# A change to a kernel

A Trainium2 kernel in raw Bass. Each change is traced through the code before it is run; then its result is given, and at the end why.

## The inputs

From the reference program:

~~~python
D_MODEL = 2048
BATCH = 1
SEQ = 256
DEPTH = 1
DEC_BATCH = 8
DEC_SEQ = 4
PAST_LEN = 2048
PAGE_SIZE = 128
HG_HEADS = 16
HG_DK = 128
HG_DV = 128
HG_CHUNK = 32
GDN_QK_HEADS = 16
GDN_V_HEADS = 32
GDN_DK = 128
GDN_DV = 128
GDN_CHUNK = 64
CONV_W = 4
D_FF = 4 * D_MODEL
NORM_EPS = 1e-6
HG_W = HG_HEADS * HG_DK
HG_VW = HG_HEADS * HG_DV
GDN_QK_W = GDN_QK_HEADS * GDN_DK
GDN_V_W = GDN_V_HEADS * GDN_DV
CONV_CH = 2 * GDN_QK_W + GDN_V_W
GDN_SCALE = GDN_DK ** -0.5
IN_SPLITS = (HG_W, HG_W, HG_VW, HG_VW, GDN_QK_W, GDN_QK_W, GDN_V_W, GDN_V_W, GDN_V_HEADS, GDN_V_HEADS, D_MODEL, D_MODEL)
N_IN = 4 * HG_W + 2 * GDN_QK_W + 2 * GDN_V_W + 2 * GDN_V_HEADS + 2 * D_MODEL
kernel_name = "hybrid_hgrn2_gdn_decoder_step"
_drawn_inputs = setup_inputs
def setup_inputs(seed: int = 0) -> dict:
    key = jax.random.key(seed)
    ks = jax.random.split(key, 24)
    f32 = jnp.float32
    def nrm(k, shape, scale):
        return jax.random.normal(k, shape, f32) * scale
    dt = jnp.exp(jax.random.uniform(ks[14], (DEPTH, GDN_V_HEADS), f32, math.log(1e-3), math.log(1e-1)))
    return {
        "x_prompt": nrm(ks[0], (BATCH, SEQ, D_MODEL), 1.0),
        "x_sample": nrm(ks[1], (DEC_BATCH, DEC_SEQ, D_MODEL), 1.0),
        "state_hgrn": nrm(ks[2], (DEPTH, DEC_BATCH, HG_HEADS, HG_DK, HG_DV), 0.5),
        "state_gdn": nrm(ks[3], (DEPTH, DEC_BATCH, GDN_V_HEADS, GDN_DK, GDN_DV), 0.1),
        "cache_conv": nrm(ks[4], (DEPTH, DEC_BATCH, CONV_W - 1, CONV_CH), 1.0),
        "c_prompt": nrm(ks[5], (BATCH, D_MODEL), 1.0),
        "c_sample": nrm(ks[6], (DEC_BATCH, D_MODEL), 1.0),
        "lb_logits": nrm(ks[7], (DEPTH + 1, HG_W), 0.1),
        "w_ada": nrm(ks[8], (DEPTH, D_MODEL, 6 * D_MODEL), 0.5 * D_MODEL ** -0.5),
        "b_ada": nrm(ks[9], (DEPTH, 6 * D_MODEL), 0.02),
        "norm_g": 1.0 + nrm(ks[10], (DEPTH, 4, D_MODEL), 0.02),
        "w_in": nrm(ks[11], (DEPTH, D_MODEL, N_IN), D_MODEL ** -0.5),
        "conv_w": nrm(ks[12], (DEPTH, CONV_W, CONV_CH), CONV_W ** -0.5),
        "A_log": jnp.log(jax.random.uniform(ks[13], (DEPTH, GDN_V_HEADS), f32, 1.0, 16.0)),
        "dt_bias": dt + jnp.log(-jnp.expm1(-dt)),
        "hg_norm_g": 1.0 + nrm(ks[15], (DEPTH, HG_DV), 0.02),
        "gdn_norm_g": 1.0 + nrm(ks[16], (DEPTH, GDN_DV), 0.02),
        "w_out_hg": nrm(ks[17], (DEPTH, HG_VW, D_MODEL), HG_VW ** -0.5),
        "w_out_gdn": nrm(ks[18], (DEPTH, GDN_V_W, D_MODEL), GDN_V_W ** -0.5),
        "w_o": nrm(ks[19], (DEPTH, D_MODEL, D_MODEL), D_MODEL ** -0.5),
        "w_up": nrm(ks[20], (DEPTH, D_MODEL, D_FF), D_MODEL ** -0.5),
        "w_down": nrm(ks[21], (DEPTH, D_FF, D_MODEL), D_FF ** -0.5),
    }
def setup_inputs(seed=0):
    import zlib
    import numpy as np
    out = dict(_drawn_inputs(seed))
    spreads = {}
    factors = {}
    for name, (base, spread) in spreads.items():
        noise = np.random.default_rng([zlib.crc32(name.encode()), seed]).standard_normal(out[name].shape)
        drawn = base * np.exp(spread * noise) if base else spread * noise
        out[name] = jnp.asarray(drawn.astype(out[name].dtype))
    for name, factor in factors.items():
        out[name] = (out[name] * factor).astype(out[name].dtype)
    return out
~~~

## The kernel

This version passes the check below. Parts that the changes do not touch are left out, as marked.

~~~python
from contextlib import ExitStack
import concourse.bass as bass
from concourse import mybir
F32 = mybir.dt.float32
F32R = mybir.dt.float32r
ALU = mybir.AluOpType
ACT = mybir.ActivationFunctionType
TABLE_SET = "natural_log_exp_and_others"
P = 128
RAW = 8
SPLIT = 4
PK = 4
# ... lines 13 to 40 left out
EARLIER = 16
# ... lines 42 to 46 left out
class At:
    def __init__(self, slab, n=0, slabs=0, before=0, mixed=False):
        self.slab0, self.n, self.slabs, self.mixed = slab, n, slabs, mixed
        self.piece0 = 4 * slab + before
        self.pieces = MIXED_PIECES if mixed else 4 * slabs
    def piece(self, k, q):
# ... lines 53 to 62 left out
    def slot(self, k, ring):
        return (self.piece0 + k) % ring
# ... lines 65 to 68 left out
    def drained(self, slab):
        return (self.slab0 + slab) // 2 + self.n * (self.slabs // 2)
def hybrid_layer(nc, x_prompt, x_sample, state_hgrn, state_gdn, cache_conv, c_prompt, c_sample, lb_logits,
# ... lines 72 to 74 left out
    TP, D = x_prompt.shape[1:]
    NB, TS = x_sample.shape[:2]
    NS = NB * TS
    T = TP + NS
    KT = D // P
    HH = state_hgrn.shape[2]
    GH = state_gdn.shape[2]
    GJ = GH // 2
    HC, GC = 32, 64
# ... lines 84 to 88 left out
    NC = 1 + NB
# ... lines 90 to 104 left out
    S_BG = 0
# ... lines 106 to 109 left out
    S_WA = S_GA1 + KT - 4
    S_G0 = S_WA + KT
    S_G1 = S_G0 + 6
    HALF = GJ // 2
    S_WB1 = S_G1 + 6 * HALF
# ... lines 115 to 118 left out
    S_WO = S_WB2 + KT
# ... lines 120 to 122 left out
    ADA_BLOCKS = 2 * D // AW
    MIXED = (S_WA, S_WB1, S_WB2, S_WO)
    MIXED_BLOCKS = KT // MIXED_SLABS
    def pos(slab, n=0, slabs=0, mixed=False):
        before = sum(16 * MIXED_BLOCKS for stage in MIXED if stage + KT <= slab)
        return At(slab, n, slabs, before, mixed)
    ADA_PARTS = 8 * ADA_BLOCKS
    ADA_LOADS = 16 * ADA_PARTS // (RAW // 2)
    with ExitStack() as ctx:
        def scoped(stack):
            def sb(name, shape, dt=F32):
                return stack.enter_context(nc.sbuf_tensor(name, shape, dt))
            return sb
        sb = scoped(ctx)
        sg = {n: ctx.enter_context(nc.semaphore(n)) for n in SIGNALS}
        sg.update({later: sg[earlier] for later, earlier in COUNTS_ON.items()})
        assert EARLIER == HH == KT
        raw_in = [ctx.enter_context(nc.semaphore(f"raw_in{i}")) for i in range(RAW // 2)]
# ... lines 141 to 145 left out
        ahi = sb("ahi", [P, KT, T], F32R)
        alo = sb("alo", [P, KT, T], F32R)
        ohi = sb("ohi", [P, KT, T], F32R)
        olo = sb("olo", [P, KT, T], F32R)
# ... lines 150 to 164 left out
        tab = sb("tab", [P, GH, 31])
        with ExitStack() as front:
# ... lines 167 to 177 left out
            with ExitStack() as part:
                sb = scoped(part)
                xtok = sb("xtok", [P, 2, D])
                xs = sb("xs", [P, D])
# ... lines 182 to 190 left out
                atmp = sb("atmp", [P, 2, T])
            with ExitStack() as part:
# ... lines 193 to 199 left out
                htok = sb("h_tok", [P, 4, P])
# ... lines 201 to 208 left out
        UW = 3 + TP + NB * (3 + TS)
        CW = UW - 3
        with ExitStack() as part:
            sb = scoped(part)
            gU = sb("g_U", [P, 4, UW])
            gca = sb("g_ca", [P, UW])
            gce = sb("g_ce", [P, UW])
            gC = sb("g_C", [P, 4, T])
            gz = sb("g_z", [P, 2, T])
            gcc = sb("g_cc", [P, 4, P])
            gtail = sb("g_tail", [P, 4, 27])
            gtq = sb("g_tq", [P, 3, P])
            gtk = sb("g_tk", [P, 3, P])
            gbv = sb("g_bv", [P, 3, 2, P])
            gbek = sb("g_bek", [P, 3, 2, P])
            gkl = sb("g_kl", [P, 2, 2, 2, P])
            gkls = sb("g_kls", [P, 2, P])
            gqp = sb("g_qp", [P, 3, 2, P])
# ... lines 227 to 232 left out
            gA = sb("g_A", [P, 4, P])
# ... lines 234 to 239 left out
            gats = sb("g_ats", [P, 2, NS])
# ... lines 241 to 243 left out
            gUs = sb("g_Us", [P, 2, NS])
# ... lines 245 to 249 left out
            gvns = sb("g_vns", [P, 2, P])
            with ExitStack() as rows_out:
                gto = scoped(rows_out)("g_to", [27, 4, P])
            gvX = sb("g_vX", [P, NB, P])
# ... lines 254 to 260 left out
            gss = sb("g_ss", [P, 3, 3, 2])
        with ExitStack() as part:
# ... lines 263 to 271 left out
            with ExitStack() as merged:
                sb = scoped(merged)
                mhi = sb("mhi", [P, KT, T], F32R)
                mlo = sb("mlo", [P, KT, T], F32R)
# ... lines 276 to 278 left out
        block = ctx.enter_context(nc.Block())
        def halves(ap):
            return ap[:, 0:TP], ap[:, TP:T].rearrange("p (b t) -> p b t", t=TS)
        def loop(eng, body, slab, slabs, count, apart=0):
            for n in range(apart):
                body(pos(slab, n, slabs), n)
            with eng.Fori(apart, count) as n:
                body(pos(slab, n, slabs), n)
        def mixed_loop(eng, body, slab, apart=0):
            for n in range(apart):
# ... lines 289 to 295 stand in the diff
        def repeat(eng, body, count):
            body(0)
            with eng.Fori(1, count) as n:
# ... lines 299 to 302 left out
        @block.sync
        def _(sp):
            def ada(c, l):
                column = (c // 2 + (c % 2) * (KT // 4)) * AW
                if 8 * c + l >= 4:
                    sp.wait_ge(sg["ada_used"], 8 * c + l - 3)
# ... lines 309 to 324 left out
            sp.dma_start(xs[0:NS, :], x_sample.rearrange("b t d -> (b t) d")).then_inc(sg["x_in"], 16)
            for c in range(ADA_BLOCKS):
                for l in range(4 if c == 0 else 0, 8):
                    ada(c, l)
# ... lines 329 to 335 stand in the diff
                for h in range(2):
                    piece = at.piece(k, 2 * h)
                    pair_free(at, piece)
                    s = at.slot(piece, RAW)
                    k0 = row + 8 * h
                    sp.dma_start(raw[:, s:s + 2].rearrange("p a k c -> p (a k) c"),
                                 weights[:, bass.ds(k0, 8) if not isinstance(k0, int) else slice(k0, k0 + 8),
                                         bass.ds(col, P)]).then_inc(raw_in[s // 2], 16)
                    for i in at.ada_after(k, h)[::2]:
                        piece = at.ada_piece(k, h, i)
                        pair_free(at, piece)
                        s = at.slot(piece, RAW)
                        sp.dma_start(raw[:, s:s + 2].rearrange("p a k c -> p a (k c)"),
                                     wada[:, i:i + 2, bass.ds(block * AW, AW)]).then_inc(raw_in[s // 2], 16)
# ... lines 350 to 361 left out
            def mixed(weights, row):
                def body(at, n):
                    for k in range(MIXED_SLABS):
                        slab(at, k, weights, row, k * P + n * (MIXED_SLABS * P), mixed_block(at.slab0, n))
                return body
# ... lines 367 to 405 left out
            sp.wait_ge(sg["h_stored"], 32 * HH)
# ... lines 407 to 413 left out
        def _(pe):
# ... lines 415 to 431 left out
            def x_turn(group):
                pe.wait_ge(sg["x_scaled"], 1)
                pe.wait_ge(sg["vec_made"], 1)
                for j in range(4 * group, 4 * group + 4):
                    if group > 0:
                        pe.wait_ge(sg["a_tmp"], j - 3)
# ... lines 438 to 440 left out
                    turn(bank[:, TP:TP + P], xs[:, j * P:(j + 1) * P], ident[:, :]).then_inc(sg["x_turned"], 1)
            pe.wait_ge(sg["cs_made"], 1)
            for c in range(ADA_BLOCKS):
                if c > 1:
                    pe.wait_ge(sg["ada_rows"], c - 1)
                for l in range(8):
# ... lines 447 to 450 left out
                    last.then_inc(sg["ada_used"], 1)
# ... lines 452 to 457 left out
            def products(at, k, hi, lo, between=None, ready=None, block=None):
                bank = acc[at.bank(k)]
                pe.wait_ge(sg[f"acc_free{at.bank(k)}"], at.drained(k))
# ... lines 461 to 467 stand in the diff
                            between(8 * k + 2 * q + r // 2)
                        if block is not None and (k, q, r) == (MIXED_SLABS - 1, 3, 1):
                            pe.wait_ge(sg["ada_rows"], block + 1)
                        if block is not None and (k, q, r) == (MIXED_SLABS - 1, 3, 2):
                            mod_turn(at.slab0)
                        kt = PK * q + r
                        mm(bank[:, 0:T], whi[:, s, r, :], hi[:, kt, :], start=(kt == 0), stop=False, skip_group_check=True)
                        mm(bank[:, 0:T], whi[:, s, r, :], lo[:, kt, :], start=False, stop=False, skip_group_check=True)
                        last = mm(bank[:, 0:T], wlo[:, s, r, :], hi[:, kt, :], start=False, stop=(kt == KT - 1), skip_group_check=True)
                    last.then_inc(sg["piece_used"], 1)
                    if q % 2 == 1:
                        for i in at.ada_after(k, q // 2):
                            mod_product(at, at.ada_piece(k, q // 2, i), i)
            def mod_product(at, piece, kt):
                pe.wait_ge(sg["lo_made"], at.pieces_before(piece) + 1)
                s = at.slot(piece, SPLIT)
                mm(R[4][0:2 * NC, :], cs2[:, kt, :], whi[:, s].rearrange("p k c -> p (k c)"), start=(kt == 0), stop=False)
                mm(R[4][0:2 * NC, :], cs2[:, kt, :], wlo[:, s].rearrange("p k c -> p (k c)"), start=False,
                   stop=(kt == KT - 1)).then_inc(sg["piece_used"], 1)
            def mod_turn(slab):
# ... lines 488 to 497 stand in the diff
                    pe.wait_ge(sg["bg_made"], 1)
                    for a in range(3):
                        rows_ = P if a < 2 else NS
                        last = turn(R[4][0:rows_, 64 * a:64 * a + 64], bg[:, 0, a * P:a * P + rows_], ident[0:64, 0:64])
# ... lines 502 to 512 left out
            def hgrn_steps(s, n):
# ... lines 514 to 536 left out
                if s == 15:
# ... lines 538 to 541 left out
                    for a in range(2):
                        mm(R[7][:, a * P:(a + 1) * P], htok[:, 2 + a, :], hAT[:, a * P:(a + 1) * P], start=(a == 0), stop=False,
# ... lines 544 to 549 left out
                        last = mm(R[7][:, TP + b * TS:TP + (b + 1) * TS], hS0[:, b, :], hX[:, 2, TP + b * TS:TP + (b + 1) * TS],
                                  start=False, stop=(b == NB - 1), skip_group_check=True)
                    last.then_inc(sg["h_o"], 1)
# ... lines 553 to 559 stand in the diff
            pe.wait_ge(sg["cs_made"], 2)
            def hgrn_body(at, n):
                for k in range(4):
                    products(at, k, ahi, alo, lambda s: hgrn_steps(s, n))
            loop(pe, hgrn_body, S_H1, 4, HH - 1, apart=1)
            for k in range(4):
                products(pos(S_GA0), k, ahi, alo, lambda s: hgrn_steps(s, HH - 1))
            def plain(hi, lo):
# ... lines 568 to 572 left out
            pe.wait_ge(sg["h_ohi"], HH)
            pe.wait_ge(sg["h_olo"], HH)
# ... lines 575 to 597 left out
            def delta_second(s, n, halos):
# ... lines 599 to 723 left out
                if s in WS:
# ... lines 725 to 728 left out
                    rows_ = slice(0, GC if c == 2 else P)
# ... lines 730 to 752 left out
            pe.wait_ge(sg["h_rs"], HH)
            pe.wait_ge(sg["h_t1"], HH)
            pe.wait_ge(sg["h_new"], 8 * HH)
            pe.wait_ge(sg["h_step"], 8 * HH)
            pe.wait_ge(sg["g_zero"], 1)
            for k in range(6):
                products(pos(S_G0), k, ahi, alo, lambda s: delta_first(s, 0))
            def delta_body(first):
                def body(at, n):
                    def between(s):
                        delta_first(s, n + first + 1) if s < 40 else None
                        delta_second(s, n + first, n + first + 2)
                        delta_first(s, n + first + 1) if s >= 40 else None
                    for k in range(6):
# ... lines 767 to 775 stand in the diff
                products(pos(S_GB0), k, ahi, alo, lambda s: delta_second(s, GJ - 1, GJ))
            loop(pe, plain(ahi, alo), S_GB1, 2, (KT - 6) // 2)
# ... lines 778 to 785 stand in the diff
            sum_channels(1)
            pe.wait_ge(sg["w_xin"], 32)
            for j in range(KT):
# ... lines 789 to 791 left out
                turn(R[3 + j % 2][:, TP:T], xin[0:NS, 2, j * P:(j + 1) * P], ident[0:NS, 0:NS]).then_inc(sg["w_xturned"], 1)
            sum_channels(2)
            with pe.Fori(0, FG) as g:
# ... lines 795 to 806 stand in the diff
                    pe.wait_ge(sg["w_h"], KT + 2 * n + k + 1)
                    pe.wait_ge(sg["y_out"], 2 * n)
                    for a in range(2):
# ... lines 810 to 815 left out
        @block.scalar
        def _(act):
# ... lines 818 to 824 left out
            def ada_out(c):
                act.wait_ge(sg["ada_used"], 8 * c + 8)
                if c > 1:
                    act.wait_ge(sg["ada_turned"], c - 1)
                f(modrow[:, c % 2, :], acc[c % 2][0:NC, :], ACT.Copy).then_inc(sg["ada_rows"], 1)
            def a_out(group):
                for j in range(4 * group, 4 * group + 4):
                    act.wait_ge(sg["a_tmp"], j + 1)
                    f(ahi[:, j, :], atmp[:, j % 2, :], ACT.Copy).then_inc(sg["a_hi"], 1)
# ... lines 834 to 839 left out
            f(xjunk[0:NS, :], xs[0:NS, :], ACT.Square, accum_out=xss[0:NS, 0, 2:3]).then_inc(sg["pro_act"], 1)
# ... lines 841 to 845 left out
            f(cs2[:, :, 0:NC], cst[:, :, :], ACT.Copy).then_inc(sg["c_exp"], 1)
# ... lines 847 to 851 left out
            def split_hi(at, k):
                k += AHEAD
                s, r = at.slot(k, SPLIT), at.slot(k, RAW)
                act.wait_ge(raw_in[r // 2], ADA_LOADS + at.loads_done(k))
                act.wait_ge(sg["piece_used"], atleast0(at.pieces_before(k) - SPLIT + 1))
                f(whi[:, s], raw[:, r], ACT.Copy).then_inc(sg["hi_made"], 1)
            def slab_done(at, k):
                act.wait_ge(sg["piece_used"], at.slab_end(k))
            def mod_out(at, k, q):
                if at.mixed and (k, q) == (MIXED_SLABS - 1, 2):
                    act.wait_ge(sg["piece_used"], at.pieces_before(at.piece(k, q)))
                    f(mod_rows[at.slab0][:, 0:AW], R[4][0:2 * NC, :], ACT.Copy).then_inc(sg["ada_rows"], 1)
            def slab_hi(at, k):
                for q in range(4):
                    split_hi(at, at.piece(k, q))
                    mod_out(at, k, q)
                    if q % 2 == 1:
                        for i in at.ada_after(k, q // 2):
# ... lines 870 to 877 stand in the diff
                    f(bg[0:GH, 1, :], acc[0][0:GH, 0:T], ACT.Exp, scale=-1.0).then_inc(sg["beta_exp"], 1)
                if s == 3:
# ... lines 880 to 897 left out
            def hgrn_own(at, s, i):
                if s == 8:
                    slab_done(at, 0)
                    act.wait_ge(sg[f"acc_free{at.bank(1)}"], at.drained(1))
                    f(he[:, :], acc[at.bank(0)][:, 0:T], ACT.Exp, scale=-1.0).then_inc(sg["h_qexp"], 1)
                    sigmoid(he[:, :], he[:, :], (sg["h_qexp"], i + 1), (sg["h_qden"], i + 1), sg["h_qrec"])
                if s == 16:
                    slab_done(at, 1)
                    act.wait_ge(sg[f"acc_free{at.bank(0)}"], at.drained(0) + 1)
                    f(he[:, :], acc[at.bank(1)][:, 0:T], ACT.Exp,
                      scale=-1.0).then_inc(sg[f"acc_free{at.bank(1)}"], 1)
                    sigmoid(he[:, :], he[:, :], (sg[f"acc_free{at.bank(1)}"], at.drained(1) + 1), (sg["h_fden"], i + 1),
# ... lines 910 to 931 left out
            def hgrn_prev(s, n):
# ... lines 933 to 947 left out
                if s == 23:
                    act.wait_ge(sg["h_out"], n + 1)
                    f(ohi[:, n, :] if isinstance(n, int) else ohi[:, bass.ds(n, 1), :].squeeze(1), hof[:, :], ACT.Copy).then_inc(sg["h_ohi"], 1)
# ... lines 951 to 961 left out
            def gate(at, k, g, pairs):
# ... lines 963 to 967 left out
                sigmoid(pa[:, k % 2, :], pb[:, k % 2, :], (sg[f"acc_free{at.bank(k)}"], at.drained(k) + 1),
# ... lines 969 to 986 left out
            def delta_own(at, s, j):
# ... lines 988 to 1010 left out
                if s == 43:
                    act.wait_ge(sg["g_turned"], j + 1)
                    for a in range(3):
                        m = P if a < 2 else NS
                        for k in range(2):
                            last = f(gqT[0:m, 0:P], (R[2], R[3], R[5])[a][0:m, k * P:(k + 1) * P], ACT.Square,
                                     accum_out=gss[0:m, 0, a, k:k + 1]).then_inc(sg["g_ss"], 1)
                            act.wait_ge(sg["g_ss"], EARLIER + 6 * j + 2 * a + k + 1)
                    f(gss[:, 1], gss[:, 0], ACT.Ln, bias=eps[:, :]).then_inc(sg["g_ssln"], 1)
                    act.wait_ge(sg["g_ssln"], EARLIER + j + 1)
                    f(gss[:, 2], gss[:, 1], ACT.Exp, scale=-0.5).then_inc(sg["g_rs"], 1)
# ... lines 1022 to 1044 left out
            def delta_prev(s, n, slot):
# ... lines 1046 to 1078 left out
                if s == 17:
                    act.wait_ge(sg["g_vtt"], n + 1)
                    f(gvns[0:NS, :, :], R[5][0:NS, 0:2 * P].rearrange("p (e v) -> p e v", v=P), ACT.Copy).then_inc(sg["g_vns"], 1)
# ... lines 1082 to 1098 left out
                if s == 44:
                    act.wait_ge(sg["g_oss"], n + 1)
                    act.wait_ge(sg["g_olo"], n)
# ... lines 1102 to 1105 left out
                if s == 47:
                    act.wait_ge(sg["g_out"], EARLIER + n + 1)
                    f(ohi[:, bass.ds(2 * slot, 2), :] if not isinstance(slot, int) else ohi[:, 2 * slot:2 * slot + 2, :],
                      gn2[:, :, :], ACT.Copy).then_inc(sg["g_ohi"], 1)
# ... lines 1110 to 1116 left out
            act.wait_ge(sg["g_zero"], 1)
# ... lines 1118 to 1136 left out
            def both(at, n):
                for k in range(MIXED_SLABS):
                    slab_hi(at, k)
                    act.wait_ge(sg["t_s3"], MIXED_SLABS * n + k + 1)
                    f(block_of(mhi, 2 * n, k), tt[:, k % 2, :], ACT.Copy).then_inc(sg["m_hi"], 1)
            mixed_loop(act, both, S_WB2)
            def mixed(at, n):
                for k in range(MIXED_SLABS):
                    slab_hi(at, k)
                    slab_done(at, k)
                    act.wait_ge(sg["w_sum"], atleast0(MIXED_SLABS * n + k - 1))
                    f(block_of(mix, 2 * n, k), acc[at.bank(k)][:, 0:T], ACT.Copy)
                    f(tt[:, k % 2, :], acc[at.bank(k)][:, 0:T], ACT.Square).then_inc(sg[f"acc_free{at.bank(k)}"], 1)
# ... lines 1150 to 1164 left out
            with act.Fori(0, KT // 2) as n:
                for k in range(2):
                    act.wait_ge(sg["b_tmp"], EARLIER + 2 * n + k + 1)
                    f(block_of(ahi, n, k), tin[:, k, 1, :], ACT.Copy).then_inc(sg["b_hi"], 1)
            def up(g):
                with act.Fori(0, KT // 2) as n:
                    at = pos(S_FF, n + g * KT, 2)
                    for k in range(2):
# ... lines 1173 to 1177 left out
                        f(block_of(ohi, n, k), tu[:, k, :], ACT.Copy).then_inc(sg["f_hi"], 1)
# ... lines 1179 to 1184 left out
            with act.Fori(0, KT // 2) as n:
                at = pos(S_FF, n + FG * KT - KT // 2, 2)
                for k in range(2):
                    slab_hi(at, k)
                    act.wait_ge(sg[f"acc_free{at.bank(k)}"], at.drained(k) + 1)
# ... lines 1190 to 1199 left out
        @block.vector
        def _(dve):
            ts, tt_, stt, rec = nc.vector.tensor_scalar, nc.vector.tensor_tensor, nc.vector.scalar_tensor_tensor, nc.vector.reciprocal
            copy = nc.vector.tensor_copy
            MUL, ADD, SUB = ALU.mult, ALU.add, ALU.subtract
            steps = [0]
            def step(ins):
                steps[0] += 1
                ins.then_inc(sg["pro_dve"], 1)
# ... lines 1209 to 1223 stand in the diff
            l0, l1 = vec[:, 0, 4 * KT:5 * KT], vec[:, 0, 5 * KT:6 * KT]
            step(tt_(lbx[:, 4, :], l0, l1, ALU.max))
            step(tt_(lbx[:, 0, :], l0, lbx[:, 4, :], SUB))
            tt_(lbx[:, 1, :], l1, lbx[:, 4, :], SUB).then_inc(sg["lb_diff"], 1)
# ... lines 1228 to 1235 left out
            ts(xs[0:NS, :], xs[0:NS, :], xss[0:NS, 2, 2:3], None, MUL).then_inc(sg["x_scaled"], 1)
            dve.wait_ge(sg["c_exp"], 2)
            tt_(cs2[:, :, NC:2 * NC], cst[:, :, :], cs2[:, :, 0:NC].bitcast(F32), SUB).then_inc(sg["cs_made"], 1)
            def ada_add(c):
                j = 4 * (c // 2) + (c % 2) * KT
                dve.wait_ge(sg["ada_turned"], c + 1)
                tt_(mod1[:, j:j + 4, :], R[6 + c % 2][:, 0:4 * NC].rearrange("p (q v) -> p q v", v=NC),
                    vec[:, 1, j:j + 4].unsqueeze(2).to_broadcast([P, 4, NC]), ADD).then_inc(sg["ada_free"], 1)
# ... lines 1244 to 1251 left out
            def mods(j):
                return lambda part: mod1[:, j, 0:1] if part == 0 else mod1[:, j, 1:NC].unsqueeze(2).to_broadcast([P, NB, TS])
            def a_tiles(group):
                j0 = 4 * group
                m = mod1[:, KT + j0:KT + j0 + 4, :]
                step(ts(m, m, 1.0, None, ADD))
# ... lines 1258 to 1268 stand in the diff
                a_tiles(group)
            ada_add(ADA_BLOCKS - 2)
            def split_lo(at, k):
                k += AHEAD
                s, r = at.slot(k, SPLIT), at.slot(k, RAW)
                dve.wait_ge(sg["hi_made"], at.pieces_before(k) + 1)
                dve.wait_ge(sg["piece_used"], atleast0(at.pieces_before(k) - SPLIT + 1))
                tt_(wlo[:, s], raw[:, r], whi[:, s].bitcast(F32), SUB).then_inc(sg["lo_made"], 1)
# ... lines 1277 to 1282 left out
            def mod_add(at, n):
# ... lines 1284 to 1288 left out
                tt_(m, both_[:, :, 0, :], bias.unsqueeze(2).to_broadcast([P, 4, NC]), ADD).then_inc(sg["ada_free"], 1)
                dve.wait_ge(sg["ada_free"], 2 * b - ADA_BLOCKS + 1)
                tt_(m, m, both_[:, :, 1, :], ADD).then_inc(sg["ada_free"], 1)
            def mod_scaled(stage, j, g, plus_one):
                done = mixed_block(stage, MIXED_BLOCKS)
# ... lines 1294 to 1297 left out
                step(tt_(m, m, vec[:, 0, g * KT:(g + 1) * KT].unsqueeze(2).to_broadcast([P, KT, NC]), MUL))
            def drained(at, k):
                dve.wait_ge(sg[f"acc_free{at.bank(k)}"], at.drained(k) + 1)
            for k in range(AHEAD):
                split_lo(pos(S_BG), k - AHEAD)
# ... lines 1303 to 1308 stand in the diff
                last = nc.vector.memset(htoks[rows_, :, :], 0.0)
            last.then_inc(sg["tab_made"], 1)
            lo_, hi2 = slice(0, GH), slice(GH, 2 * GH)
            def bg_steps(s):
# ... lines 1313 to 1351 left out
                if s == 31:
                    copy(tab[:, :, 15:27], bgs[:, 192:576].rearrange("p (c h) -> p h c", h=GH)).then_inc(sg["tab_made"], 1)
# ... lines 1354 to 1362 left out
            def hgrn_own(at, s, i):
                if s == 9:
                    dve.wait_ge(sg["h_decayed_p"], i)
                    silu(at, 0, i, "q", hq[:, :])
                    copy(hsc[:, :], lbt[:, i, :] if isinstance(i, int) else lbt[:, bass.ds(i, 1), :].squeeze(1)).then_inc(sg["h_sc"], 1)
                if s == 17:
                    drained(at, 1)
# ... lines 1370 to 1392 left out
            def hgrn_prev(at, s, n):
# ... lines 1394 to 1399 left out
                if s == 10:
                    dve.wait_ge(sg["h_ds"], n + 1)
                    dve.wait_ge(sg["h_o"], n)
                    dve.wait_ge(sg["h_stored"], 32 * n)
# ... lines 1404 to 1416 left out
                if s == 21:
# ... lines 1418 to 1421 left out
                    dve.wait_ge(sg[f"acc_free{at.bank(1)}"], at.drained(1))
                    tt_(hof[:, :], ht1[:, :], hsg[:, :], MUL).then_inc(sg["h_out"], 1)
                if s == 24:
# ... lines 1425 to 1427 left out
                    tt_(o_, hof[:, :], h_.bitcast(F32), SUB).then_inc(sg["h_olo"], 1)
# ... lines 1429 to 1438 left out
            loop(dve, lambda at, n: hgrn(at, n + 1, n), S_H1, 4, HH - 1, apart=1)
            for s in range(33):
                if s % 2 == 0 and s < 32:
                    split_lo(pos(S_GA0), s // 2)
                hgrn_prev(pos(S_GA0), s, HH - 1)
            def only_lo(at, n):
                for k in range(2):
                    slab_lo(at, k)
            loop(dve, only_lo, S_GA1, 2, (KT - 4) // 2)
            def gated(at, n):
                for k in range(MIXED_SLABS):
                    slab_lo(at, k)
                    if k == MIXED_SLABS - 1:
                        mod_add(at, n)
                    m = 2 * n + k // 2
                    dve.wait_ge(sg[f"t_in{k % 2}"], 16 * m + 16)
                    dve.wait_ge(sg[f"t_stored{k % 2}"], 16 * (M_WA // 2 + m))
                    dve.wait_ge(sg["piece_used"], at.slab_end(k))
# ... lines 1457 to 1480 stand in the diff
                if s == 5:
                    dve.wait_ge(sg["g_halo_turned"], j + 1)
                    copy(sample_of(gU[:, :, :], 0)[:, :, :, 0:3], R[7][:, :].rearrange("p (c r) -> p c r", c=4)[:, :, 0:24].rearrange("p c (b s) -> p c b s", s=3)
                         ).then_inc(sg["g_halo"], 1)
                if s in (10, 18, 26, 34):
                    k = (s - 10) // 8
                    drained(at, k)
# ... lines 1488 to 1492 left out
                    ts(gca[:, 0:CW], gU[:, k, 0:CW], gcw[:, k, 0:1], None, MUL).then_inc(sg["g_part"], 1)
# ... lines 1494 to 1510 left out
                if s == 41:
# ... lines 1512 to 1514 left out
                    copy(gsc[:, :, :], head(tab, 2 * j, 2)).then_inc(sg["g_sc"], 1)
# ... lines 1516 to 1529 left out
                if s in (42, 48):
# ... lines 1531 to 1536 left out
                    drained(at, 4 + k)
# ... lines 1538 to 1543 left out
            def delta_prev(s, n, slot):
# ... lines 1545 to 1559 left out
                if s == 7:
                    dve.wait_ge(sg["g_l1"], EARLIER + n + 1)
                    tt_(gUi[:, :, :], ident[:, :].unsqueeze(1).to_broadcast([P, 4, P]), R[2][:, :].rearrange("p (q s) -> p q s", s=P), SUB)
                    tt_(gUs[0:NS, :, :], ident[0:NS, 0:NS].unsqueeze(1).to_broadcast([NS, 2, NS]),
                        R[4][0:NS, 0:2 * NS].rearrange("p (e s) -> p e s", s=NS), SUB).then_inc(sg["g_u1"], 1)
# ... lines 1565 to 1569 left out
                if s in UT:
# ... lines 1571 to 1577 left out
                    tt_(gUi[:, :, :], gUi[:, :, :], R[2][:, :].rearrange("p (q s) -> p q s", s=P), SUB).then_inc(sg["g_unew"], 1)
# ... lines 1579 to 1609 left out
                if s == 46:
                    dve.wait_ge(sg["g_ors"], n + 1)
                    dve.wait_ge(sg["g_ohi"], n)
# ... lines 1613 to 1617 left out
                if s == 47:
                    dve.wait_ge(sg["g_ohi"], n + 1)
                    tt_(head(olo, 2 * slot, 2), gn2[:, :, :], head(ohi, 2 * slot, 2).bitcast(F32), SUB).then_inc(sg["g_olo"], 1)
# ... lines 1621 to 1627 left out
            dve.wait_ge(sg["g_zero"], 1)
# ... lines 1629 to 1644 left out
            def both(at, n):
                for k in range(MIXED_SLABS):
# ... lines 1647 to 1653 left out
                    drained(at, k)
# ... lines 1655 to 1658 left out
                    tt_(block_of(mlo, 2 * n, k), tt[:, e, :], block_of(mhi, 2 * n, k).bitcast(F32), SUB).then_inc(sg["m_lo"], 1)
# ... lines 1660 to 1670 left out
            def mixed(at, n):
                for k in range(MIXED_SLABS):
                    slab_lo(at, k)
                    if k == MIXED_SLABS - 1:
                        mod_add(at, n)
                    drained(at, k)
                    add_square(MIXED_SLABS * n + k, k % 2)
# ... lines 1678 to 1705 left out
            def add_pair(before, n):
                for k in range(2):
                    dve.wait_ge(sg["w_hsq"], before - KT + 2 * n + k + 1)
# ... lines 1709 to 1714 left out
            def feed_lo(n):
                for k in range(2):
                    dve.wait_ge(sg["b_hi"], 2 * n + k + 1)
                    tt_(block_of(alo, n, k), tin[:, k, 1, :], block_of(ahi, n, k).bitcast(F32), SUB).then_inc(sg["b_lo"], 1)
            def feed_input(n):
# ... lines 1720 to 1722 left out
                if not (isinstance(n, int) and n == 0):
                    feed_lo(n - 1)
                    dve.wait_ge(sg["b_lo"], 2 * n)
# ... lines 1726 to 1739 left out
            def up(g):
                with dve.Fori(0, KT // 2) as n:
                    at = pos(S_FF, n + g * KT, 2)
                    for k in range(2):
                        slab_lo(at, k)
                        drained(at, k)
                        m = g * KT + 2 * n
                        dve.wait_ge(sg["f_lo"], EARLIER + m)
# ... lines 1748 to 1750 left out
                        tt_(block_of(olo, n, k), tu[:, k, :], block_of(ohi, n, k).bitcast(F32), SUB).then_inc(sg["f_lo"], 1)
            def down(at, n, k):
                slab_lo(at, k)
                dve.wait_ge(sg["piece_used"], at.slab_end(k))
                dve.wait_ge(sg[f"acc_free{at.bank(k)}"], at.drained(k))
# ... lines 1756 to 1789 left out
        def _(pool):
            pt, ps = nc.gpsimd.tensor_tensor, nc.gpsimd.tensor_scalar
            MUL, SUB = ALU.mult, ALU.subtract
# ... lines 1793 to 1848 left out
            def decayed(i):
# ... lines 1850 to 1852 left out
                pt(hX[:, 2, :], hq[:, :], hE[:, 2, :], MUL)
                pt(hX[:, 3, :], hk[:, :], hE[:, 3, :], MUL).then_inc(sg["h_decayed_p"], 1)
            def store(n):
                pool.wait_ge(sg["h_new"], 8 * (n + 1))
                out = hg_prompt[0, 0].rearrange("h d v -> d h v")
# ... lines 1858 to 1863 stand in the diff
            def hgrn(n):
                spread(n)
# ... lines 1866 to 1868 left out
            repeat(pool, hgrn, HH - 1)
            spread(HH - 1)
            store(HH - 1)
# ... lines 1872 to 1883 left out
            def load_gate(j, k):
                pool.dma_start(pa[:, k, :], scratch(gate_d, j)).then_inc(sg[f"t_in{k}"], 16)
# ... lines 1886 to 1891 stand in the diff
                    pool.wait_ge(sg[f"acc_free{at.bank(k)}"], at.drained(k))
                    save(merged_d, 2 * n - 2 + k, k)
                    load_gate(2 * n + k, k)
            for k in range(2):
                at = pos(S_WA + KT - 2)
                pool.wait_ge(sg[f"acc_free{at.bank(k)}"], at.drained(k) + 1)
# ... lines 1898 to 1921 left out
            def own(j):
# ... lines 1923 to 1945 left out
                scaled(gkls[0:NS], NS, 2, 8).then_inc(sg["g_tokd"], 1)
# ... lines 1947 to 1959 left out
            def prev(n, between=None, cache=False):
# ... lines 1961 to 1965 left out
                pt(gTs[:, :, :], ident[0:NS, 0:NS].unsqueeze(1).to_broadcast([NS, 2, NS]), glevs[:, 0], SUB).then_inc(sg["g_t1"], 1)
# ... lines 1967 to 1971 left out
                pt(gats[0:NS, :, :], gGRs[:, 1], gQKms[:, :].unsqueeze(1).to_broadcast([NS, 2, NS]), MUL).then_inc(sg["g_attn"], 1)
# ... lines 1973 to 1981 left out
                for e in range(2):
                    pt(gS0[:, e], gS0[:, e], gsc[:, e, 19:27].unsqueeze(2).to_broadcast([P, NB, P]), MUL).then_inc(sg["g_sdec"], 1)
# ... lines 1984 to 1999 left out
            pool.wait_ge(sg["g_zero"], 1)
# ... lines 2001 to 2013 left out
            with pool.Fori(0, KT // 2) as n:
                at = pos(S_WB1, n, 2)
                for k in range(2):
                    pool.wait_ge(sg[f"acc_free{at.bank(k)}"], at.drained(k) + 1)
# ... lines 2018 to 2036 left out
            pool.wait_ge(sg["g_olo"], GJ)
# ... lines 2038 to 2068 left out
~~~

## The check

Each version is built for the chip and then run in the instruction-level simulator with its race detector on. The run must end, and the outputs must be finite and agree with the reference within bounds. A version can fail by a data race, a semaphore race, a deadlock, NaN or inf, wrong values, a read of memory that it has not written, or a refusal by the build. The simulator fills memory that was never written with NaN and refuses most reads of bytes that still belong to an earlier tile.

## Change 1, to the kernel above

~~~diff
--- before.py
+++ after.py
@@ -289,7 +289,7 @@
                 body(pos(slab, n, MIXED_SLABS, True), n)
             with eng.Fori(apart, MIXED_BLOCKS) as n:
                 body(pos(slab, n, MIXED_SLABS, True), n)
-        mod_rows = {S_WA: htok[0:2 * NC].rearrange("p a c -> p (a c)"), S_WB1: gA[0:2 * NC].rearrange("p a c -> p (a c)"),
+        mod_rows = {S_WA: gC[0:2 * NC].rearrange("p a c -> p (a c)"), S_WB1: gA[0:2 * NC].rearrange("p a c -> p (a c)"),
                     S_WB2: ytok[0:2 * NC].rearrange("p k a c -> p (k a c)"), S_WO: ytok[0:2 * NC].rearrange("p k a c -> p (k a c)")}
         def mixed_block(slab, n):
             return ADA_BLOCKS + MIXED.index(slab) * MIXED_BLOCKS + n
@@ -329,7 +329,7 @@
             def pair_free(at, piece):
                 free = at.pieces_before(piece) - 6
                 if isinstance(free, int) and free <= 0:
-                    sp.wait_ge(sg["ada_used"], ADA_PARTS)
+                    sp.wait_ge(sg["ada_used"], ADA_PARTS - RAW // 2 + at.slot(piece, RAW) // 2 + 1)
                 else:
                     sp.wait_ge(sg["lo_made"], free)
             def slab(at, k, weights, row, col, block=None):
@@ -461,7 +461,8 @@
                 for q in range(4):
                     pe.wait_ge(sg["lo_made"], at.pieces_before(at.piece(k, q)) + 1)
                     if ready:
-                        pe.wait_ge(sg[ready], PK * q + PK)
+                        made, before, tiles = ready
+                        pe.wait_ge(sg[made], before + (PK * q + PK) // tiles)
                     s = at.slot(at.piece(k, q), SPLIT)
                     for r in range(PK):
                         if between and r % 2 == 0:
@@ -488,10 +489,10 @@
                 for q in range(4):
                     last = turn(R[7][:, 2 * q * NC:2 * (q + 1) * NC], mod_rows[slab][:, q * P:(q + 1) * P], ident[0:2 * NC, 0:2 * NC])
                 last.then_inc(sg["ada_turned"], 1)
-            def mixed(hi, lo):
+            def mixed(hi, lo, ready=None):
                 def body(at, n):
                     for k in range(MIXED_SLABS):
-                        products(at, k, hi, lo, block=mixed_block(at.slab0, n))
+                        products(at, k, hi, lo, ready=ready, block=mixed_block(at.slab0, n))
                 return body
             def bg_steps(s):
                 if s == 10:
@@ -553,7 +554,7 @@
                 if s == 19:
                     pe.wait_ge(sg["h_sq"], n + 1)
                     mm(R[4][:, 0:T], ones[:, :], hsq[:, :], start=True, stop=True).then_inc(sg["h_ss"], 1)
-            products(pos(S_BG), 0, ahi, alo, ready="a_lo")
+            products(pos(S_BG), 0, ahi, alo, ready=("a_lo", 0, 1))
             for k in range(4):
                 products(pos(S_H0), k, ahi, alo, bg_steps)
             pe.wait_ge(sg["chunk_exp"], 1)
@@ -767,9 +768,7 @@
                         products(at, k, ahi, alo, between)
                 return body
             loop(pe, delta_body(0), S_G1, 6, HALF, apart=1)
-            pe.wait_ge(sg["g_ohi"], HALF)
-            pe.wait_ge(sg["g_olo"], HALF)
-            mixed_loop(pe, mixed(ohi, olo), S_WB1)
+            mixed_loop(pe, mixed(ohi, olo, ready=("g_olo", 0, 2)), S_WB1)
             pe.wait_ge(sg["ada_free"], ADA_BLOCKS + 4 * MIXED_BLOCKS)
             loop(pe, delta_body(HALF), S_G2, 6, GJ - 1 - HALF)
             for k in range(6):
@@ -778,8 +777,7 @@
             pe.wait_ge(sg["g_ohi"], GJ)
             pe.wait_ge(sg["g_olo"], GJ)
             mixed_loop(pe, mixed(ohi, olo), S_WB2)
-            pe.wait_ge(sg["m_lo"], KT)
-            mixed_loop(pe, mixed(mhi, mlo), S_WO)
+            mixed_loop(pe, mixed(mhi, mlo, ready=("m_lo", 0, 1)), S_WO)
             def sum_channels(v):
                 pe.wait_ge(sg["w_sum"], v * KT)
                 mm(R[2][:, 0:T], ones[:, :], tsum[:, :], start=True, stop=True).then_inc(sg["w_ss"], 1)
@@ -795,12 +793,11 @@
                 with pe.Fori(0, KT // 2) as n:
                     at = pos(S_FF, n + g * KT, 2)
                     for k in range(2):
-                        products(at, k, ahi, alo, ready="b_lo")
+                        products(at, k, ahi, alo, ready=("b_lo", 0, 1))
                 with pe.Fori(0, KT // 2) as n:
                     at = pos(S_FF, n + g * KT + KT // 2, 2)
-                    pe.wait_ge(sg["f_lo"], EARLIER + g * KT + KT)
                     for k in range(2):
-                        products(at, k, ohi, olo)
+                        products(at, k, ohi, olo, ready=("f_lo", EARLIER + g * KT, 1))
             sum_channels(3)
             def result_turn(n):
                 for k in range(2):
@@ -870,8 +867,10 @@
                             split_hi(at, at.ada_piece(k, q // 2, i))
             for k in range(AHEAD):
                 split_hi(pos(S_BG), k - AHEAD)
+            split_hi(pos(S_BG), 0)
             a_out(ADA_BLOCKS // 2 - 1)
-            slab_hi(pos(S_BG), 0)
+            for k in range(1, 4):
+                split_hi(pos(S_BG), k)
             def bg_steps(s):
                 if s == 1:
                     slab_done(pos(S_BG), 0)
@@ -1209,15 +1208,15 @@
                 dve.wait_ge(sg["pro_dve"], steps[0])
             nc.vector.memset(rows[:, :, :], 0.0)
             nc.vector.memset(xss[:, :, :], 1.0).then_inc(sg["rows_zeroed"], 1)
-            nc.vector.memset(tab[:, :, :], 0.0)
-            for rows_ in (slice(NS, 2 * NS), slice(2 * NS, P)):
-                nc.vector.memset(xs[rows_, :], 0.0)
             dve.wait_ge(sg["c_exp"], 1)
             step(ts(ce[:, 1, :], ce[:, 0, :], 1.0, None, ADD))
             step(rec(ce[:, 2, :], ce[:, 1, :]))
             tt_(cst[:, :, 0], R[3][:, 0:KT], ce[:, 2, 0:KT], MUL)
             tt_(cst[:, :, 1:NC], R[3][:, P:2 * P].rearrange("p (b k) -> p k b", k=KT),
                 ce[:, 2, 16:16 + P].rearrange("p (b k) -> p k b", k=KT), MUL).then_inc(sg["cs_made"], 1)
+            nc.vector.memset(tab[:, :, :], 0.0)
+            for rows_ in (slice(NS, 2 * NS), slice(2 * NS, P)):
+                nc.vector.memset(xs[rows_, :], 0.0)
             dve.wait_ge(sg["vec_turned"], 1)
             copy(vec[:, :, :], R[2][:, :].rearrange("p (q c) -> p q c", c=P)).then_inc(sg["vec_made"], 1)
             dve.wait_ge(sg["vec_made"], 1)
@@ -1258,11 +1257,9 @@
                 step(tt_(m, m, vec[:, 0, j0:j0 + 4].unsqueeze(2).to_broadcast([P, 4, NC]), MUL))
                 for j in range(j0, j0 + 4):
                     dve.wait_ge(sg["x_turned"], j + 1)
-                    dve.wait_ge(sg["a_hi"], max(j - 1, 0))
+                    dve.wait_ge(sg["a_lo"], max(j - 1, 0))
                     steps[0] += 1
                     modulate(atmp[:, j % 2, :], R[2 + j % 4][:, 0:T], mods(KT + j), mods(j), ("pro_dve", steps[0]), "a_tmp")
-                    dve.wait_ge(sg["a_hi"], j + 1)
-                    tt_(alo[:, j, :], atmp[:, j % 2, :], ahi[:, j, :].bitcast(F32), SUB).then_inc(sg["a_lo"], 1)
             for group in range(ADA_BLOCKS // 2 - 1):
                 ada_add(2 * group)
                 ada_add(2 * group + 1)
@@ -1303,6 +1300,7 @@
             ada_add(ADA_BLOCKS - 1)
             a_tiles(ADA_BLOCKS // 2 - 1)
             slab_lo(pos(S_BG), 0)
+            dve.wait_ge(sg["a_lo"], KT)
             for rows_ in (slice(NS, 2 * NS), slice(2 * NS, P)):
                 nc.vector.memset(hiXs[rows_, :, :], 0.0)
                 nc.vector.memset(hAT[rows_, TP:T], 0.0)
@@ -1457,24 +1455,6 @@
                     tt_(pb[:, k % 2, :], acc[at.bank(k)][:, 0:T], pa[:, k % 2, :], MUL).then_inc(sg[f"acc_free{at.bank(k)}"], 1)
             mixed_loop(dve, gated, S_WA)
             mod_scaled(S_WA, 2, 1, False)
-            drained(pos(S_WA, KT // 2 - 1, 2), 0)
-            drained(pos(S_WA, KT // 2 - 1, 2), 1)
-            dve.wait_ge(sg["h_olo"], HH)
-            dve.wait_ge(sg["h_stored"], 32 * HH)
-            nc.vector.memset(gU[:, :, 0:3], 0.0)
-            for rows_ in (slice(NS, 2 * NS), slice(2 * NS, P)):
-                nc.vector.memset(gvX[rows_, :, :], 0.0)
-                nc.vector.memset(gkls[rows_, :, :], 0.0)
-                nc.vector.memset(gvns[rows_, :, :], 0.0)
-                nc.vector.memset(gats[rows_, :, :], 0.0)
-                nc.vector.memset(gUs[rows_, :, :], 0.0)
-                for t in (gtq, gtk):
-                    nc.vector.memset(t[rows_, 2, :], 0.0)
-                for t in (gqp, gbek, gbv):
-                    nc.vector.memset(t[rows_, 2, :, :], 0.0)
-            nc.vector.memset(gcc[:, :, :], 0.0)
-            nc.vector.memset(gkl[:, :, :, :, :], 0.0)
-            nc.vector.memset(gss[:, :, :, :], 1.0).then_inc(sg["g_zero"], 1)
             def head(t, i, size=1):
                 return t[:, i:i + size] if isinstance(i, int) else t[:, bass.ds(i, size)]
             def delta_own(at, s, j):
@@ -1858,6 +1838,10 @@
                 out = out[:, n, :] if isinstance(n, int) else out[:, bass.ds(n, 1), :].squeeze(1)
                 pool.dma_start(out, hS[:, NHC - 1, :]).then_inc(sg["h_stored"], 16)
                 pool.dma_start(head_of(hg_sample, n), hSn[:, :, :]).then_inc(sg["h_stored"], 16)
+            for j in range(KT):
+                pool.wait_ge(sg["a_hi"], j + 1)
+                pool.wait_ge(sg["a_tmp"], j + 1)
+                pt(alo[:, j, :], atmp[:, j % 2, :], ahi[:, j, :].bitcast(F32), SUB).then_inc(sg["a_lo"], 1)
             pool.wait_ge(sg["tab_made"], 1)
             load_state(0)
             decayed(0)
@@ -1886,6 +1870,22 @@
             for k in range(2):
                 pool.wait_ge(sg[f"acc_free{pos(S_WA).bank(k)}"], pos(S_WA).drained(k))
                 load_gate(k, k)
+            pool.wait_ge(sg["h_olo"], HH)
+            pool.wait_ge(sg["h_stored"], 32 * HH)
+            nc.gpsimd.memset(gU[:, :, 0:3], 0.0)
+            for rows_ in (slice(NS, 2 * NS), slice(2 * NS, P)):
+                nc.gpsimd.memset(gvX[rows_, :, :], 0.0)
+                nc.gpsimd.memset(gkls[rows_, :, :], 0.0)
+                nc.gpsimd.memset(gvns[rows_, :, :], 0.0)
+                nc.gpsimd.memset(gats[rows_, :, :], 0.0)
+                nc.gpsimd.memset(gUs[rows_, :, :], 0.0)
+                for t in (gtq, gtk):
+                    nc.gpsimd.memset(t[rows_, 2, :], 0.0)
+                for t in (gqp, gbek, gbv):
+                    nc.gpsimd.memset(t[rows_, 2, :, :], 0.0)
+            nc.gpsimd.memset(gcc[:, :, :], 0.0)
+            nc.gpsimd.memset(gkl[:, :, :, :, :], 0.0)
+            nc.gpsimd.memset(gss[:, :, :, :], 1.0).then_inc(sg["g_zero"], 1)
             with pool.Fori(1, KT // 2) as n:
                 at = pos(S_WA, n, 2)
                 for k in range(2):
~~~

### Trace

1. Hunks in order.
- `mod_rows[S_WA]`: `htok` becomes `gC` [P, 4, T].
- `pair_free`: the `ada_used` threshold now depends on the raw slot pair.
- `products`: `ready` becomes a triple; `mixed` forwards it; S_BG uses `("a_lo", 0, 1)`.
- S_WB1: the `g_ohi`/`g_olo` >= HALF waits become `("g_olo", 0, 2)`.
- S_WO: `m_lo` >= KT becomes per piece.
- S_FF: `b_lo` as a triple; `f_lo` becomes per piece.
- ACT: `split_hi(S_BG, 0)` moves ahead of `a_out`.
- DVE: the memsets of `tab` and `xs` move after `cs_made`.
- DVE `a_tiles`: waits on `a_lo`, and the `alo` subtraction is removed; `a_lo` >= KT is added before the `hiXs`/`hAT` memsets.
- The `g_zero` block moves from DVE to POOL; the `alo` subtraction moves to POOL.

Constants: KT = 16, T = 288, NS = 32, NC = 9, GJ = 16, HALF = 8. `mod_turn` turns four slices of 128, so AW = 512, ADA_BLOCKS = 8, ADA_PARTS = 64.

2. `pair_free`. `free = pieces_before - 6 <= 0` covers even pieces 0, 2, 4, 6, slots 0, 2, 4, 6. The threshold is 64 - 4 + slot//2 + 1, giving 61, 62, 63, 64. Is the pair free then? `ada` waits `8*c + l - 3`, a ring of 4, so load i takes pair i % 4 if the ring starts at pair 0: loads 60 to 63 take pairs 0 to 3 and are consumed at counts 61 to 64. The numbers match. The slot expression of `ada` is in left-out lines.

3. PE `ready` waits.
- `a_lo`, `b_lo`: 4, 8, 12, 16, the same as before.
- `g_olo` with tiles 2: 2, 4, 6, 8. Each increment covers `head(olo, 2 * slot, 2)`, so q = 0 (kt 0..3) needs 2 and q = 3 needs 8 = HALF. The dropped `g_ohi` wait is carried by `dve.wait_ge(sg["g_ohi"], n + 1)` ahead of the subtraction that increments `g_olo`.
- `m_lo`: 4 to 16, one per block; the subtraction reads `mhi`, and its wait on `m_hi` is in left-out lines.
- `f_lo`: g = 0 gives 20, 24, 28, 32, and the old value was 16 + 16 = 32. Each increment is one block of `olo`.
Do early products starve a producer? They need only increments made in the earlier stage, which PE has already issued in full, so no cycle forms. `before` may be a loop register; `(PK*q+PK)//tiles` is a Python integer.

4. ACT reorder. `split_hi(S_BG, 0)` handles piece AHEAD and waits `piece_used` >= max(0, AHEAD - 3). Can it block `a_out(3)`? PE's first S_BG piece needs `a_lo` >= 4 and `lo_made` >= 1, and both come from group 0 and the DVE prologue splits, ahead of group 3. Even a threshold of 1 is reachable. `slab_hi` for an unmixed position otherwise adds only `mod_out`, guarded by `at.mixed`, and `ada_after`, defined in left-out lines. The `hi_made` order 0..3 is kept.

5. `alo` on POOL. All operands are SBUF. POOL waits `a_hi` and `a_tmp` >= j+1, then increments `a_lo`. DVE overwrites `atmp[:, j % 2]` after `a_lo` >= j-1: j = 2 needs 1 (tile 0 read), j = 15 needs 14 (tile 13 read). ACT's read of the same slot precedes POOL's through `a_hi`. `a_lo` >= 16 on DVE precedes the HGRN memsets, which may reuse the scope of `atmp`; POOL's own HGRN work follows in its stream and waits `tab_made`, raised after that DVE wait. Whether GpSimd may write a float32r output the Trainium skill does not say; this stays a build risk.

6. Moved `xs`/`tab` memsets. PE reads `xs[:, j*P:...]` on all 128 rows after `x_scaled` and `vec_made`. The memsets sit before the copy that increments `vec_made`, followed by `dve.wait_ge(sg["vec_made"], 1)`. The rows 32..127 are disjoint from the DMA's `xs[0:NS]`. `tab` is written much later on DVE. Closed by the `vec_made` wait.

7. `gC` as modulation rows. The view is [18, 1152]; ACT writes columns 0:512 and PE reads the same 512. The write comes first: `pe.wait_ge(sg["ada_rows"], block + 1)`. `gC` sits after `gU` (4 × 315 × 4 = 5040 B), `gca` and `gce` (1260 B each), so bytes 7560..9608 of its scope, before padding, are written. `gC` is not in the memset list. Its scope opens after `front` closes, so those bytes may alias front tensors. Their allocations are in left-out lines. The first write is at slab 3 of block 0 of S_WA, after PE passed `h_ohi` and `h_olo` >= HH.

8. The `g_zero` block on POOL. The removed DVE block carried four waits: two `drained` on the last S_WA pair, `h_olo` >= 16 and `h_stored` >= 512. The last two move along; the two `drained` waits go. The memsets now run at the start of S_WA, after `load_gate(0, 0)` and `load_gate(1, 1)`. Do they hit live bytes? Live in S_WA are, among others, `pa`, `pb`, raw/split buffers and the modulation rows. `htok` was the live one from the HGRN scope, and the first hunk takes it out of use. `pa` is still used in the S_GB gates, by the look of `gate`, which points to an allocation outside the aliased scopes, but that line is not printed. HGRN readers on other engines: PE's last reads (`h_o`, `h_ss`) lead to `h_out` and then `h_olo`; the state stores lead to `h_stored`. SP also waits `h_stored`.

9. Neighbours on POOL. The memsets cover disjoint tensors or rows; `gvX` reuses the bytes of `gto`, which is written later. The Trainium skill, "GPSIMD Engine Reference", warns that consecutive Pool instructions are no barrier between Q7 cores, but each core works its own partitions in order and completion needs all eight, so `g_zero` on the last memset (all 128 partitions of `gss`) covers the earlier ones. Row slices 32:64 and 64:128 start on quadrants.

10. What `g_zero` used to imply. It came after the whole of S_WA on DVE, so every waiter knew S_WA was over. Now it fires early. Is the first GDN write to `gC` ordered after PE's last `mod_turn(S_WA)` read? DVE runs `mod_add` after that turn (its wait on the turn is left out), and the GDN writes to `gC` on DVE follow `drained` of S_G0 products, which PE issues later; matmuls complete in program order. POOL reaches its GDN code only after `acc_free` >= drained + 1 for the last S_WA pair. PE's `delta_first` may write R[7] while `mod_add` still reads it; after S_WB1 a printed wait on `ada_free` guards this, but no such wait is printed before S_G0, where `g_zero` served. The last `mod_turn` is PE's final act but eight matmul groups in S_WA, and `products(S_G0, 0)` waits only `acc_free` for the slab two back and `lo_made`. DVE issues `slab_lo(at, 3)` before `mod_add`, then the S_G0 splits after it; with look-ahead the first pieces are made before. `delta_own` s == 5 shows R[7] written by an early halo turn. That turn's waits are in left-out lines; its input `gcc` was zeroed behind the old `g_zero`, so its load waited on it, and that load now depends on where POOL or SP issues it.

11. Weighing. The counts in steps 2 to 6 close on printed lines. The open risks are the ordering doubted in step 10 (R[7] halo turn against the last `mod_add`), aliasing under the early memsets, and the float32r write on POOL. None is shown as a fault by printed lines. The riskiest new access is the early POOL memsets, closed by the `h_olo` and `h_stored` waits. The forecast is a narrow pass, with a data race next.

Verdict before the run: it passes the check (chance of passing: 50 in 100).

### Result

The version failed with a data race.

~~~text
RaceCondition: Serialization hazard (Pool instruction with Q7 core 2 writing SBUF partitions 32-47 then Pool instruction with Q7 core 0 writing SBUF partitions 32-47): the earlier instruction is Pool instruction #221 and engine Pool is only synchronized with Pool instructions through #200 when the current instruction issues; two Q7 cores both reading, or both writing, the same 16 SBUF partitions at the same time can corrupt data and hang the Pool engine (seen on trn2 hardware). Make the Pool engine wait for the earlier instruction's completion before it issues the current one.
Earlier instruction:
I-15897 :  PL Memset wait:S[h_stored]>=512 out=[dt.float32@g_U_set:[[1260, 128], [315, 4], [1, 3]]] mode=Const constant=0 
Current instruction:
I-15898 :  PL Memset out=[dt.float32@g_vX_set+32768:[[1024, 32], [1, 1024]]] mode=Const constant=0 
~~~

## Trying a fix

Step 9 took each core to keep its own partitions, but cores count from the operand's start. Earlier #221 is the `gU` memset: 128 partitions from 0, so core 2 writes 32-47. The current memset is `gvX[rows_, :, :]`: offset 32768 = 32 x 1024, 32 partitions, so core 0 writes 32-47. Pool is synchronized only through #200 and nothing waits between the two. Moving the row memsets from `nc.vector` to `nc.gpsimd` set it off. The return from the 64:128 slices to `gcc` on all partitions repeats the slip. With the block on Pool, a repair needs a completion wait or an explicit drain at each change of start, or one start throughout. Starting every memset at partition 0 cures all pairs without another semaphore; rows 0:NS are zeroed too, before their GDN writers, which likely all wait for `g_zero`.

~~~diff
--- before.py
+++ after.py
@@ -1874,14 +1874,13 @@
             pool.wait_ge(sg["h_stored"], 32 * HH)
             nc.gpsimd.memset(gU[:, :, 0:3], 0.0)
-            for rows_ in (slice(NS, 2 * NS), slice(2 * NS, P)):
-                nc.gpsimd.memset(gvX[rows_, :, :], 0.0)
-                nc.gpsimd.memset(gkls[rows_, :, :], 0.0)
-                nc.gpsimd.memset(gvns[rows_, :, :], 0.0)
-                nc.gpsimd.memset(gats[rows_, :, :], 0.0)
-                nc.gpsimd.memset(gUs[rows_, :, :], 0.0)
-                for t in (gtq, gtk):
-                    nc.gpsimd.memset(t[rows_, 2, :], 0.0)
-                for t in (gqp, gbek, gbv):
-                    nc.gpsimd.memset(t[rows_, 2, :, :], 0.0)
+            nc.gpsimd.memset(gvX[:, :, :], 0.0)
+            nc.gpsimd.memset(gkls[:, :, :], 0.0)
+            nc.gpsimd.memset(gvns[:, :, :], 0.0)
+            nc.gpsimd.memset(gats[:, :, :], 0.0)
+            nc.gpsimd.memset(gUs[:, :, :], 0.0)
+            for t in (gtq, gtk):
+                nc.gpsimd.memset(t[:, 2, :], 0.0)
+            for t in (gqp, gbek, gbv):
+                nc.gpsimd.memset(t[:, 2, :, :], 0.0)
             nc.gpsimd.memset(gcc[:, :, :], 0.0)
             nc.gpsimd.memset(gkl[:, :, :, :, :], 0.0)
~~~

Every memset of the block now starts at partition 0 and covers 128, so each 16 partitions stay with one core and `g_zero` still follows the last. No count or space changes. The new risk is rows 0:NS: bytes shared with a tensor still in use during S_WA, in left-out lines, would race. The early `g_zero` may also expose the R[7] halo turn or the `gC` rows. A pass is somewhat likelier than not. Chance of passing: 66 in 100.

The patched version passed the check.

The pass confirms that one start partition removes the reported hazard; the patched version was not run on a chip. The patch cures the fault and keeps the block on Pool at its early point, giving up only the skipping of rows 0:NS. That their writers wait for `g_zero` was a guess at left-out lines, marked as likely. The early `g_zero`, the dropped `drained` waits and `gC` are not proven one by one. The try asked for a completion wait or an explicit drain at each change of start, which is stricter than the rule: rows 32:64 and 64:128 share no partition, so one wait after the `gU` memset and one before the `gcc` memset would have been enough.

## Why change 1 failed

The deciding rule comes from the message: two Q7 cores must not both write, or both read, the same 16 partitions at once. It applies although `gU` and `gvX` share no byte, because it concerns partitions and not addresses. Before the change these memsets ran on DVE, which has no Q7 cores, so their mixed starts were harmless there. The message says such pairs can corrupt data and hang Pool on trn2.

The trace in hindsight. Step 9 stood on the fault and dismissed it: "each core works its own partitions in order", and "Row slices 32:64 and 64:128 start on quadrants". The second sentence is true but decides nothing, since the cores are counted from the operand's start partition. The step cited the warning that Pool instructions are no barrier between cores, then assumed a fixed core-to-partition map. Its claim that `g_zero` covers the earlier memsets does not need that map: it needs only that each core works in order and that completion needs all eight, and the runs do not contradict it. Step 11 repeats the error: it calls the early POOL memsets "closed by the `h_olo` and `h_stored` waits", but both waits stand ahead of the first memset and order nothing between the memsets. It also says that the counts in steps 2 to 6 close on printed lines, although step 2 left the slot expression of `ada` to left-out lines.

Step 10's "eight matmul groups" is unsupported: two k-tiles, six matmuls, follow `mod_turn` in that slab, then any `mod_product`. Its R[7] suspicion was not the reported pair; the patched version keeps the early `g_zero` without the `drained` waits and passes the check, which settles nothing about the chip. Step 5's float32r write on Pool was accepted by the build and stays in the patched version.

To carry over. When compute instructions move to GpSimd, list the start partition and extent of each operand: two Pool instructions, next to each other or not, that both read or both write the same 16 partitions from different start partitions, with no completion wait or explicit drain between them, are a hazard even across different tensors.
